# A change to a kernel

A Trainium2 kernel in raw Bass. Each change is traced through the code before it is run; then its result is given, and at the end why.

## The inputs

From the reference program:

~~~python
D_MODEL = 1024
BATCH = 1
SEQ = 256
DEPTH = 2
HEAD_DIM = 64
DIL_PATTERNS = ((128, 1), (512, 4), (2048, 16))
DIL_HEADS = 4
N_DIL_SUB = DIL_HEADS * len(DIL_PATTERNS)
DIL_QKV = N_DIL_SUB * HEAD_DIM
DIL_OUT = DIL_HEADS * HEAD_DIM
DIL_BLOCK = 64
WIN_HALF = 128
WIN_BLOCK = 128
WIN_Q = D_MODEL
WIN_Q_HEADS = WIN_Q // HEAD_DIM
WIN_KV_HEADS = 4
WIN_KV = WIN_KV_HEADS * HEAD_DIM
N_BRANCH = 2
SPLITS = (DIL_QKV, 2 * DIL_QKV, 3 * DIL_QKV,
          3 * DIL_QKV + WIN_Q, 3 * DIL_QKV + WIN_Q + WIN_KV, 3 * DIL_QKV + WIN_Q + 2 * WIN_KV)
IN_COLS = 3 * DIL_QKV + WIN_Q + 2 * WIN_KV + N_BRANCH * D_MODEL
N_EXPERTS = 16
CAPACITY_FACTOR = 2
D_EXPERT = 1024
RMS_EPS = 1e-6
NEG_INF = -1e30
N_MIXERS = 2
EPS = 1e-6
MEM_LEN = 256
MIX_WIDTH = D_MODEL
MEM_HEADS = 4
MEM_HEAD_DIM = 64
MEM_WIDTH = MEM_HEADS * MEM_HEAD_DIM
SEQ_WIDTH = MIX_WIDTH - MEM_WIDTH
A_HEAD_DIM = 64
A_HEADS = SEQ_WIDTH // A_HEAD_DIM
A_KV_RANK = 256
IDX_HEADS = 8
IDX_DIM = 64
Q_BLOCK = 128
def setup_inputs(seed=0):
    out = dict(first_inputs(seed))
    for name, value in second_inputs(seed + 1).items():
        if name != "x":
            out[name + "_2"] = value
    return out
def setup_inputs(seed=0):
    import zlib
    import numpy as np
    out = dict(_drawn_inputs(seed))
    spreads = {}
    factors = {'mem_norm_2': 8.0,
     'ffn_norm_2': 8.0,
     'a_kv_norm_2': 2.77,
     'b_conv_b_2': 9.134,
     'peer_u_2': 2.906,
     'b_d_skip_2': 3.565,
     'b_out_norm_2': 4.943}
    for name, (base, spread) in spreads.items():
        noise = np.random.default_rng([zlib.crc32(name.encode()), seed]).standard_normal(out[name].shape)
        drawn = base * np.exp(spread * noise) if base else spread * noise
        out[name] = __import__('jax').numpy.asarray(drawn.astype(out[name].dtype))
    for name, factor in factors.items():
        out[name] = (out[name] * factor).astype(out[name].dtype)
    return out
~~~

## The kernel

This version passes the check below. Parts that the changes do not touch are left out, as marked.

~~~python
from contextlib import ExitStack
import concourse.bass as bass
from concourse import mybir
F32 = mybir.dt.float32
U32 = mybir.dt.uint32
ALU = mybir.AluOpType
ACT = mybir.ActivationFunctionType
AX_X = mybir.AxisListType.X
P = 128
NEG = -1.0e30
LOW = -3.0e38
PF = {}
# ... lines 13 to 15 left out
    at = 0
# ... lines 17 to 19 left out
        PF[name] = (at, at + n)
        at += n
    PF["all"] = (0, at)
    at = 0
# ... lines 24 to 28 left out
    at = 0
# ... lines 30 to 53 left out
class Lane:
    def __init__(self, e, done, at, in_order):
        self.e, self.done, self.at, self.n, self.in_order, self.met = e, done, at, 0, in_order, {}
    def wait_ge(self, sem, value):
        if value > self.met.get(id(sem), 0):
            self.met[id(sem)] = value
            self.e.wait_ge(sem, value)
    def did(self, inst, *names):
        inst.then_inc(self.done, 1)
        self.n += 1
        for name in names:
            self.at.put(name, self.done, self.n)
        if self.in_order:
            self.wait_ge(self.done, self.n)
    def land(self, inst, sem, count, name=None):
        inst.then_inc(sem, 16)
        count[id(sem)] = count.get(id(sem), 0) + 16
        if name:
            self.at.put(name, sem, count[id(sem)])
# ... lines 73 to 75 left out
    def take(self, name):
        k = self.order.pop(0)
        before, self.held[k] = self.held.get(k), name
        self.order.append(k)
        return k, before
# ... lines 81 to 88 left out
def program(nc, I, out):
    ctx = ExitStack()
    with ctx:
        def sb(name, shape, dt=F32):
# ... lines 93 to 95 left out
        Y = sb("Y", [P, 2, 1024])
        HT = sb("HT", [P, 8, 256])
        wbuf = sb("wbuf", [P, 7, 4096])
        co = sb("co", [P, CO["all"][1]])
        pf = sb("pf", [P, PF["all"][1]])
        X = sb("X", [P, 2, 1024])
# ... lines 102 to 108 left out
        tensor_done, vector_done, scalar_done, pool_done = (sem(n) for n in (
            "tensor_done", "vector_done", "scalar_done", "pool_done"))
        tile_landed = [sem(f"tile_landed{k}") for k in range(7)]
        rows_landed = [sem(f"rows_landed{k}") for k in range(12)]
        near_landed = [sem(f"near_landed{k}") for k in range(2)]
# ... lines 114 to 120 stand in the diff
        place, shape, in_spare = {}, {}, {}
        def C(name):
            return co[:, CO[name][0]:CO[name][1]]
        ident = C("ident")
        def gain(name, c):
            return pf[:, PF[name][0] + c:PF[name][0] + c + 1]
# ... lines 127 to 131 left out
        def small(a, n):
            return sm[:, a:a + n]
        def ps(job):
            return PS[place[job]]
# ... lines 136 to 143 left out
        def drain(steps):
            for _ in steps:
# ... lines 146 to 157 stand in the diff
        GT = arv(7680, 11776, "p (c t) -> p c t", c=16)
        OAT = arv(15622, 16134, "p (c t) -> p c t", c=2)
# ... lines 160 to 164 left out
        HE = HT[:, :, :].rearrange("p c (t e) -> p c e t", e=2)
# ... lines 166 to 169 left out
        def mixer_jobs():
            jobs = []
# ... lines 172 to 185 left out
        def seven(l):
            jobs = [(job, f"w{w}", a) for job, w, kind, a, _ in mixer_jobs()[3:9]]
# ... lines 188 to 276 left out
        PT = arv(2048, 3072, "p (g t) -> p g t", g=4)
        XE = arv(3072, 7168, "p (g c n) -> p g c n", g=4, c=8)
        SI = arv(7168, 9216, "p (k n) -> p k n", k=2)
        AT = arv(9216, 11264, "p (k c n) -> p k c n", k=2, c=8)
        YE = arv(11264, 12288)
# ... lines 282 to 294 left out
        gb = arv(15360, 16384)
# ... lines 296 to 318 left out
        def mem_units(p, l, QM, tiles):
            mx, nm, den = small(208, 8), small(216, 8), small(224, 8)
            us = []
            for hp in range(2):
                for i in range(tiles):
# ... lines 324 to 336 left out
                    last = i == tiles - 1
# ... lines 338 to 429 left out
        def wtile(name):
            k, nk, n = shape[name]
            return wbuf[:, k, 0:nk * n].rearrange("p (k n) -> p k n", k=nk)
        def sync_program(S):
            count, tiles = {}, Ring(7)
            def load_parts(name, src, nk, n):
                k, before = tiles.take(name)
                if before:
                    S.wait_ge(*at[f"{before}.used"])
                shape[name] = (k, nk, n)
                S.land(S.e.dma_start(wbuf[:, k, 0:nk * n], src), tile_landed[k], count, name)
# ... lines 441 to 444 left out
            def table(name, src, n, k, before):
                if before:
                    S.wait_ge(*at[f"{before}.used"])
                S.land(S.e.dma_start(cbuf[:, k, 0:n], src), table_landed[k], count, name)
            def row(name, key):
                a, b = PR[key]
                S.land(S.e.dma_start(gb, I["pr"][0:1, a:b].to_broadcast([P, b - a])), landed["row"], count, name)
            def mixer_tiles(l):
                W = I["w_in"][l]
                def tile_of(j):
                    if j == 0:
                        k, before = tiles.take(f"m{l}.w0")
                        if before:
                            S.wait_ge(*at[f"{before}.used"])
# ... lines 459 to 500 left out
            def expert_tiles(l):
# ... lines 502 to 521 left out
                            else:
                                load_chunk(f"x{l}.{n}{g}.w{c}", W, l, g, c)
# ... lines 524 to 529 stand in the diff
                        S.wait_ge(*at["x1.xe3.1"])
                        S.land(S.e.dma_start(Y[:, :, :], I["mem_2"][0].rearrange("(i p) n -> p i n", p=P)),
                               landed["mem"], count, "mem.in")
                        row("row.final", "final")
                    if l and g > 1:
# ... lines 535 to 541 stand in the diff
            S.land(S.e.dma_start(X[:, 1, :], I["x"][0, 128:256, :]), landed["x1"], count, "x1")
            S.land(S.e.dma_start(pf[:, :], I["pf"]), landed["gains"], count, "gains")
            for l in range(2):
                mixer_tiles(l)
                S.wait_ge(*at[f"m{l}.win.pv7"])
                S.land(S.e.dma_start(ar[:, 13680:13808], I["w_router"][l]), landed["router"], count,
                       f"x{l}.wr")
                if l == 0:
                    S.wait_ge(*at["m0.t11.out"])
# ... lines 551 to 555 left out
            S.wait_ge(*at["x1.tn3.4"])
# ... lines 557 to 573 left out
            S.wait_ge(*at["fin.x1"])
# ... lines 575 to 589 left out
            for hp in range(2, 6):
                S.wait_ge(*at[f"ma1.bm{hp - 2}.used"])
# ... lines 592 to 623 left out
        def tensor_program(T):
            banks = Ring(8)
            def take(job, keep=False):
                k, before = banks.take(job)
                if before:
                    T.wait_ge(*at[f"{before}.out"])
                place[job] = k
                if keep:
                    banks.keep(k)
                return PS[k]
            def release(job):
                banks.release(place[job])
            def mm(o, pairs):
                for n, (l, r) in enumerate(pairs):
                    m = T.e.matmul(o, l, r, start=(n == 0), stop=(n == len(pairs) - 1))
                return m
            def tr(o, i):
                return T.e.transpose(o, i, ident[0:i.shape[0], 0:i.shape[0]])
# ... lines 642 to 686 left out
            def attend(p, units, lag):
                opened = set()
                for k in range(len(units) + lag + 1):
# ... lines 690 to 709 left out
                    if j >= 0 and units[j]["pv"]:
# ... lines 711 to 716 left out
                        for job, po, c0, w, b, i0, v, start, stop, pair in units[j]["pv"]:
# ... lines 718 to 720 left out
                            m = T.e.matmul(ps(job)[po:po + 64, c0:c0 + w], v, block_of(of[pair], b, i0, w),
                                           start=start, stop=stop, tile_position=(0, po))
# ... lines 723 to 725 left out
            def raw(p, i, k, before, src=X):
                T.wait_ge(*at[before])
                b = take(f"{p}.t{i}{k}")
# ... lines 729 to 741 stand in the diff
                T.wait_ge(*at[f"{p}.dg"])
                b = take(f"{p}.rr")
                for i in range(2):
                    m = mm(b[:, 128 * i:128 * i + 128], [(C("ones"), rdiag[:, i, :])])
                T.did(m, f"{p}.rr")
                b = [take(f"{jobs[1]}.{k}") for k in range(2)]
                T.wait_ge(*at[f"{p}.w0b"])
                v = wbuf[:, shape[f"{p}.w0"][0], 2048:4096].rearrange("p (c n) -> p c n", c=8)
                for c in range(8):
                    for k in range(2):
                        m = T.e.matmul(b[k][:, 0:256], v[:, c, 128 * k:128 + 128 * k], rhs[:, c],
                                       start=(c == 0), stop=(c == 7))
                    if c % 2:
                        T.did(m, f"{p}.raw{c // 2}", *([f"{jobs[1]}.0", f"{jobs[1]}.1", *names] if c == 7 else []))
# ... lines 756 to 801 left out
            def project(l, jobs, lag):
                late = None
                for n, (job, w, kind, x, _) in enumerate(jobs):
                    done = [f"m{l}.w{w}.used"] if n + 1 == len(jobs) or jobs[n + 1][1] != w else []
                    if kind in "EM" and job not in ("q0", "q2", "q4"):
# ... lines 807 to 814 left out
                        continue
                    if late:
                        part_two(*late, keep=not lag)
# ... lines 818 to 824 stand in the diff
                    if job == "q4":
                        b = take(f"m{l}.q4")
                        for k in range(2):
                            for c in range(8):
                                if k == 0:
                                    scaled_pair(f"m{l}", c)
                                m = T.e.matmul(b[:, 256 * k:256 * k + 256], v[:, c, 128 * k:128 * k + 128], HE[:, c],
# ... lines 832 to 842 left out
            def gates(l):
                for c in range(16):
                    v = tile(f"m{l}.w{8 + c // 4}")
                    b = take(f"m{l}.g{c}")
                    T.did(mm(b[:, 0:256], [(v[:, d, 128 * (c % 4):128 * (c % 4) + 128], HT[:, d, :]) for d in range(8)]),
                          f"m{l}.g{c}", *([f"m{l}.w{8 + c // 4}.used"] if c % 4 == 3 else []))
# ... lines 849 to 856 stand in the diff
                for c in TS4[:3]:
                    T.wait_ge(*at[f"{p}va{c}.out"])
                side = project(l, jobs[9:], False)
                for _ in attend(f"m{l}.dil", with_bufs(dil_units(l), tb_dil, pb_dil), 2):
# ... lines 861 to 902 left out
            def experts(l, extra):
# ... lines 904 to 953 left out
                def wide(jobs, name, lhs, halves):
                    for job in jobs:
                        take(job)
                    for c in range(8):
# ... lines 958 to 960 left out
                        for n in range(2):
                            for k in range(4):
                                v = expert_rows(f"{name}.w{c}", k)
                                m = T.e.matmul(ps(jobs[n])[32 * k:32 * k + 32, :], lhs(c, k),
                                               v[:, 512 * n:512 * n + 512], start=(c == 0), stop=(c == 7),
                                               tile_position=(0, 32 * k))
# ... lines 967 to 978 left out
                def down(g):
                    wide([f"{p}d{g}.{i}" for i in range(2)], f"{p}d{g}",
                         lambda c, k: AT[:, g % 2, c, 32 * k:32 * k + 32], [f"{p}tn{g}.{c}.out" for c in (0, 4)])
                    for n in range(2):
                        T.wait_ge(*at[f"{p}d{g}.{n}.out"])
                    T.wait_ge(*at[f"{p}pt{g // 2 * 2}.out"])
                    for i in range(2):
                        for n in range(2):
# ... lines 987 to 992 stand in the diff
                    if g == 0:
# ... lines 994 to 996 left out
                    next(extra, None)
# ... lines 998 to 1004 stand in the diff
                job = f"ma.r{half}{i}"
# ... lines 1006 to 1010 left out
                for c in todo:
                    T.wait_ge(*at[f"mm{i}.o.out" if c > 5 else f"ma{i}.os{c // 2}.out"])
# ... lines 1013 to 1015 left out
                if todo and len(given[job]) == 9:
                    T.did(m, job, *([f"ma.wo{half}.used"] if i else []))
                    if given[job][0]:
                        release(job)
            def index_queries():
                v = tile("ma.w2")
# ... lines 1022 to 1029 stand in the diff
                T.wait_ge(*at["ma.dg"])
                b = take("ma.rr")
                T.did(mm(b[:, 0:128], [(C("ones"), rdiag[:, 0, :])]), "ma.rr")
# ... lines 1033 to 1045 left out
            def keys_and_values(i):
# ... lines 1047 to 1051 left out
                proj_N(f"ma{i}.vv1", ukv[:, 2:4], i, 512, 256, *(["ma.ukv.used", "ma1.ct.used"] if i else []), lhs=aCT)
            def index_weights(i):
                T.wait_ge(*at[f"ma{i}.iwt"])
# ... lines 1055 to 1062 stand in the diff
                w3 = tile("ma.w3")
                b = take("ma0.ik")
                for c in range(8):
                    scaled_pair("ma", c)
                    m = T.e.matmul(b[:, 0:128], w3[:, c, 0:128], HT[:, c, 0:128], start=(c == 0), stop=(c == 7))
# ... lines 1068 to 1077 left out
                T.wait_ge(*at["mem.v11.out"])
                T.wait_ge(*at["mem.v10.out"])
# ... lines 1080 to 1085 left out
                w0 = tile("ma.w0")
# ... lines 1087 to 1120 left out
            def first_scores(h):
                T.wait_ge(*at["keys0"])
# ... lines 1123 to 1127 left out
            def prep_first():
                for k in range(2):
                    raw("p0", 0, k, f"ma.r{k}0.out")
                for k in range(2):
                    T.wait_ge(*at[f"p0.t0{k}.out"])
                wq, w0, w1 = tile("p0.wq0"), tile("ma.w0"), tile("ma.w1")
# ... lines 1134 to 1163 left out
            def unit_values(p, u, k):
                T.wait_ge(*at[f"{p}.t{k}.0.out"])
                for job, po, c0, w, b, i0, v, start, stop, _ in u["pv"]:
                    if (po, c0, start) == (0, 0, True):
                        take(job, keep=True)
                    m = T.e.matmul(ps(job)[po:po + 64, c0:c0 + w], v, block_of(u, b, i0, w), start=start, stop=stop,
                                   tile_position=(0, po))
# ... lines 1171 to 1270 left out
                        v = tile(p + "w0")
# ... lines 1272 to 1411 left out
            T.wait_ge(*at["ident"])
# ... lines 1413 to 1421 left out
        def vector_program(V):
            def copy(o, i, *names):
                V.did(V.e.tensor_copy(o, i), *names)
            def tt(o, a, b, op, *names):
                V.did(V.e.tensor_tensor(o, a, b, op), *names)
            def ts(o, i, s1, s2, op0, op1, *names):
                if op1 is None:
                    V.did(V.e.tensor_scalar(o, i, s1, None, op0), *names)
                else:
                    V.did(V.e.tensor_scalar(o, i, s1, s2, op0, op1), *names)
# ... lines 1432 to 1437 left out
            def turned(p, dst):
# ... lines 1439 to 1442 left out
            def mean_a(p, i, n=1024):
                V.wait_ge(*at[f"{p}.ss{i}0"])
                ts(part[:, i:i + 1], sums[:, i, 0:1], 1.0 / n, 1e-6, ALU.mult, ALU.add)
            def mean_b(p, i, n=1024):
                V.wait_ge(*at[f"{p}.ss{i}1"])
                ts(rstd2[:, i:i + 1], sums[:, i, 1:2], 1.0 / n, part[:, i:i + 1], ALU.mult, ALU.add, f"{p}.ms{i}")
            def scaled(p, i, src=X):
                V.wait_ge(*at[f"{p}.r{i}"])
                ts(half_of(Y, i, 0), half_of(src, i, 0), rstd2[:, i:i + 1], None, ALU.mult, None, f"{p}.a{i}")
            def gained_part(p, gname, i, k):
                job, g0 = f"{p}.t{i}{k}", PF[gname][0] + 4 * k
                V.wait_ge(*at[job])
                tt(HT[:, 4 * k:4 * k + 4, 128 * i:128 * i + 128], ps(job)[:, :].rearrange("p (k t) -> p k t", k=4),
                   pf[:, g0:g0 + 4].unsqueeze(2).to_broadcast([P, 4, 128]), ALU.mult, job + ".out")
# ... lines 1457 to 1462 stand in the diff
                V.wait_ge(*at[f"{p}.r0"])
                ts(Y[:, 0, :], src[:, 0, :], rstd2[:, 0:1], None, ALU.mult, None, f"{p}.a0", f"{p}.b0")
                mean_a(p, 1)
                mean_b(p, 1)
                scaled(p, 1, src)
                gained(p, gname)
            def root_rows(p):
                for i in range(2):
                    V.wait_ge(*at[f"{p}.r{i}"])
                    ts(rdiag[:, i, :], ident, rstd2[:, i:i + 1], None, ALU.mult, None, *([f"{p}.dg"] if i else []))
            def scale_turned(p):
                for n in range(4):
                    V.wait_ge(*at[f"{p}.raw{n}"])
                    h = HT[:, 2 * n:2 * n + 2, :]
# ... lines 1477 to 1487 stand in the diff
                copy(rrow_eo.rearrange("p (e t) -> p e t", e=2), ps(p + ".rr")[:, 0:256].rearrange("p (t e) -> p e t", e=2),
                     p + ".rr.out")
                V.wait_ge(*at[p + ".q0"])
                stt(QK[:, 0:2, :], two(ps(p + ".q0")[:, :]), 1.0, rrow_eo.unsqueeze(1).to_broadcast([P, 2, 256]),
                    ALU.mult, ALU.mult, p + ".q0.out")
                scale_turned(p)
                for k in range(2):
                    V.wait_ge(*at[f"{p}.q2.{k}"])
                    stt(QK[:, 2 + k, :], ps(f"{p}.q2.{k}")[:, 0:256], 1.0, rrow_eo, ALU.mult, ALU.mult,
                        f"{p}.q2.{k}.out", *([p + ".q2.out"] if k else []))
                if shape[p + ".sum1"][1]:
                    V.wait_ge(*at[shape[p + ".sum1"][1] + ".used"])
                token_sums(l, token_quarters("q6"), p + ".ts")
            def square(p, i, h):
                x = half_of(X, i, h)
                V.did(V.e.tensor_tensor_reduce(arv(15104, 15616), x, x, 1.0, 0.0, ALU.mult, ALU.add, sums[:, i, h:h + 1]),
                      f"{p}.ss{i}{h}")
# ... lines 1505 to 1626 left out
            def mixer(l):
                p = f"m{l}."
                jobs = mixer_jobs()
                drain(projected(l, jobs[:9], True))
                V.wait_ge(*at["rows"])
                V.wait_ge(*at["consts"])
# ... lines 1633 to 1684 left out
            def memory():
                yield
                V.wait_ge(*at["mem.in"])
                norm("mem", "mem", Y)
                yield
                for l in range(2):
                    V.wait_ge(*at[f"mem.v{l}0"])
                    copy(VM[l][:, 0, :], ps(f"mem.v{l}0")[:, 0:256], f"mem.v{l}0.out")
                    yield
            def experts(l, extra):
                p = f"x{l}."
                m1, s1 = small(16, 2), small(18, 2)
# ... lines 1697 to 1728 left out
                def pick(g, k):
                    job, g0 = f"{p}xe{g}.{k}", PF[f"norm_ffn{l}"][0] + 4 * k
# ... lines 1731 to 1735 left out
                V.wait_ge(*at[f"{p}g0.w5.used"])
# ... lines 1737 to 1746 left out
                def down(g):
                    V.wait_ge(*at[f"{p}d{g}"])
                    copy(YE[:, 0:512], ps(f"{p}d{g}.0")[:, :], f"{p}d{g}.0.out")
# ... lines 1750 to 1759 stand in the diff
                        for m in range(2, 4):
                            pick(m, 0)
                            pick(m, 1)
                        V.wait_ge(*at[p + "pt2"])
                        copy(PT[:, 2:4, :], two(ps(p + "pt2")[:, :]), p + "pt2.out")
                    next(extra, None)
                    if g:
                        down(g - 1)
                    V.wait_ge(*at[f"{p}tn{g}.4"])
# ... lines 1769 to 1790 stand in the diff
                for i in range(2):
                    V.wait_ge(*at[f"fin.r{i}"])
                    stt(X[:, i, :], X[:, i, :], small(14 + i, 1), gb, ALU.mult, ALU.mult, f"fin.x{i}")
# ... lines 1794 to 1803 left out
            def latent_mean(i):
                V.wait_ge(*at[f"mc{i}.ss"])
# ... lines 1806 to 1814 left out
            def mix_a():
                V.wait_ge(*at["ma.rr"])
                copy(rrow[:, 0:128], ps("ma.rr")[:, 0:128], "ma.rr.out")
                for n in range(4):
                    V.wait_ge(*at[f"ma.raw{n}"])
# ... lines 1820 to 1857 left out
            def prep_first():
# ... lines 1859 to 1865 left out
                V.wait_ge(*at["row.ffn20"])
# ... lines 1867 to 1933 left out
            def other_half():
                memory = with_bufs(mem_units("mm1", 0, half(aQM, 1), 1), tb_a[1], pb_a[1])
                heads = with_bufs(a_units(1), tb_a[1], pb_a[1])
                for n in range(64):
# ... lines 1938 to 1957 left out
                    if n == 44:
                        V.wait_ge(*at["row.ffn20b"])
# ... lines 1960 to 2138 left out
            def prep_tile(i):
                p = f"p1{i}"
                for n in range(38, 64):
# ... lines 2142 to 2145 left out
                    if n == 43:
                        V.wait_ge(*at["row.ffn21"])
# ... lines 2148 to 2175 left out
            def final_last():
                Yh, m = [half_of(Y, 1, h) for h in range(2)], small(426, 1)
                collect(1, 1)
                V.wait_ge(*at["row.final2"])
# ... lines 2180 to 2187 left out
            def final_tile(i):
# ... lines 2189 to 2194 left out
                V.wait_ge(*at["row.final2"])
# ... lines 2196 to 2200 left out
            V.wait_ge(*at["x0"])
# ... lines 2202 to 2215 left out
        def scalar_program(A):
            count = {}
            def copy(o, i, *names):
                A.did(A.e.copy(o, i), *names)
            def act(o, i, f, *names, **kw):
                A.did(A.e.activation(o, i, f, **kw), *names)
            def square(p, i, h, src=X):
                act(junk, half_of(src, i, h), ACT.Square, f"{p}.ss{i}{h}", accum_out=sums[:, i, h:h + 1])
# ... lines 2224 to 2226 left out
            def turned(p, dst):
# ... lines 2228 to 2231 left out
            def gained_part(p, gname, i, k):
                job = f"{p}.t{i}{k}"
                A.wait_ge(*at[job])
                for n in range(4):
                    act(HT[:, 4 * k + n, 128 * i:128 * i + 128], ps(job)[:, 128 * n:128 * n + 128], ACT.Copy,
                        *([job + ".out"] if n == 3 else []), scale=gain(gname, 4 * k + n))
# ... lines 2238 to 2267 left out
            def attend(p, units, lag, nt, after=None):
                for k in range(len(units) + lag + 1):
                    yield
                    if k < len(units):
# ... lines 2272 to 2275 left out
                        for gi, g in enumerate(u["soft"]):
                            a0, n = g["cols"]
                            bi, c0, _, tab, _ = g["parts"][0]
# ... lines 2279 to 2282 left out
                            else:
                                act(u["tb"][:, a0:a0 + n], u["tb"][:, a0:a0 + n], ACT.Exp, *names,
                                    bias=g["nm"], scale=u.get("scale", 1.0), accum_out=g["den"])
# ... lines 2286 to 2317 left out
                    ending(l, late)
# ... lines 2319 to 2329 stand in the diff
                for n, _ in enumerate(attend(f"m{l}.dil", with_bufs(dil_units(l), tb_dil, pb_dil), 2, 3)):
                    if n == 0:
                        side = projected(l, jobs[9:])
# ... lines 2333 to 2362 left out
            def memory():
# ... lines 2364 to 2366 left out
                for l in range(2):
                    A.wait_ge(*at[f"mem.k{l}"])
                    copy(KM[l], two(ps(f"mem.k{l}")[:, :]), f"mem.k{l}.out")
                    A.wait_ge(*at[f"mem.v{l}1"])
                    copy(VM[l][:, 1, :], ps(f"mem.v{l}1")[:, 0:256], f"mem.v{l}1.out")
                    yield
            def experts(l, extra):
                p = f"x{l}."
                norm_ffn(f"x{l}", lambda i, h: f"m{l}.r{h}{i}.out")
                m1, s1 = small(16, 2), small(18, 2)
                A.wait_ge(*at[p + "nm1"])
                for i in range(2):
                    act(af[:, i, :], ps(p + "rt")[:, 16 * i:16 * i + 16], ACT.Exp, *([p + "ex"] if i else []),
                        bias=m1[:, i:i + 1], scale=rstd2[:, i:i + 1], accum_out=s1[:, i:i + 1])
# ... lines 2381 to 2390 left out
                        act(SI[:, g % 2, 512 * n:512 * n + 512], ps(f"{p}g{g}.{n}")[:, :], ACT.Silu, f"{p}g{g}.{n}.out")
# ... lines 2392 to 2397 stand in the diff
                        for k in range(2):
                            pick(1, k)
                        A.wait_ge(*at[p + "pt0"])
                        copy(PT[:, 0:2, :], two(ps(p + "pt0")[:, :]), p + "pt0.out")
                    next(extra, None)
                    if g:
# ... lines 2404 to 2419 stand in the diff
                if scale == 1.0:
# ... lines 2421 to 2423 left out
            def latent_square(i, junk):
# ... lines 2425 to 2520 left out
            def unit_exp(p, u, k):
                A.wait_ge(*at[f"{p}.nm{k}"])
                for n, g in enumerate(u["soft"]):
                    a0, w = g["cols"]
                    bi, c0, _, tab, _ = g["parts"][0]
                    v = u["tb"][:, a0:a0 + w]
                    act(v, ps(f"{p}.s{k}.{bi}")[:, c0:c0 + w] if tab is None else v, ACT.Exp,
                        *([f"{p}.s{k}.{bi}.out"] if tab is None else []), *([f"{p}.e{k}"] if n else []),
                        bias=g["nm"], accum_out=g["den"])
# ... lines 2530 to 2578 left out
            def root_row(p):
                A.wait_ge(*at[f"{p}.ms"])
                act(small(425, 1), small(424, 1), ACT.Sqrt, f"{p}.sr")
            def mix_b(i):
                p, k0 = f"b{i}.", PF["conv"][0]
                memory = with_bufs(mem_units(f"b{i}m", 1, bQM, 1), tb_b, pb_b[i])
                def raw(c, m):
                    A.wait_ge(*at[f"{p}x{c}"])
                    A.wait_ge(*at[p + "xr"])
                    x = ps(f"{p}x{c}")
                    copy(bXR[:, c:c + m, 3:131], x[:, 0:128 * m].rearrange("p (k t) -> p k t", k=m))
                    for k in range(m):
                        w = pf[:, k0 + 30 + c + k:k0 + 31 + c + k]
                        act(bXC[:, c + k, :], x[:, 128 * k:128 * k + 128], ACT.Identity, *([f"{p}x{c}.out"] if k + 1 == m else []),
                            scale=w, bias=gain("convb", c + k))
# ... lines 2594 to 2596 left out
                for n in range(38):
# ... lines 2598 to 2630 left out
                    if 18 <= n < 24:
# ... lines 2632 to 2641 left out
                        for k in range(2):
                            h = 2 * hp + k
                            act(bEE[hp % 3][:, k, 128:256], bTM[:, hp % 2, k, :], ACT.Exp, *([f"{p}ex{hp}"] if k else []),
                                bias=b_nac[:, h:h + 1])
                    if n == 28:
                        A.wait_ge(*at[p + "tr"])
# ... lines 2648 to 2652 left out
            def route(l, i, q):
# ... lines 2654 to 2658 left out
                if before:
                    A.wait_ge(*at[before + ".ss"])
# ... lines 2661 to 2738 left out
                yield from prep_tile(i)
# ... lines 2740 to 2746 stand in the diff
            stage(0, 1, None, beside(0), 1)
# ... lines 2748 to 2750 left out
        def pool_program(G):
            count, rows = {}, Ring(12)
# ... lines 2753 to 2757 left out
            def weight_sums(l):
                jobs = seven(l)
                for n, (job, w, a) in enumerate(jobs):
                    p = f"m{l}.{job}"
                    held = shape[f"m{l}.sum{n // 2}"][1] if n < 3 else None
                    if held:
                        G.wait_ge(*at[held + ".used"])
                    if n > 2:
                        G.wait_ge(*at[f"m{l}.{jobs[n - 3][0]}.ps"])
# ... lines 2767 to 2777 left out
            def gather(l, i):
                for j in range(128):
# ... lines 2780 to 2789 left out
                    G.wait_ge(*at[f"{before}.used"])
# ... lines 2791 to 2799 left out
            G.wait_ge(*at["ident"])
# ... lines 2801 to 2826 left out
        at.counting = False
        block = ctx.enter_context(nc.Block())
        @block.sync
        def _(e):
            sync_program(Lane(e, None, at, False))
        @block.gpsimd
        def _(e):
            pool_program(Lane(e, pool_done, at, True))
        @block.scalar
        def _(e):
            scalar_program(Lane(e, scalar_done, at, True))
        @block.vector
        def _(e):
            vector_program(Lane(e, vector_done, at, True))
        @block.tensor
        def _(e):
# ... lines 2843 to 2886 left out
def _arrays(inputs):
# ... lines 2888 to 2892 left out
    def tiles(w, *widths):
        parts, c0 = [], 0
# ... lines 2895 to 2917 left out
    a["peer_w_q_2"] = all_tiles(g["peer_w_q_2"], 512, 512, 512, 512)
# ... lines 2919 to 2924 stand in the diff
          col(g["mix_norm_2"][0]), col(g["mix_norm_2"][1]), col(g["ffn_norm_2"][0]), col(g["ffn_norm_2"][1]),
          col(g["mem_norm_2"]), col(g["b_gate"][0]), col(g["b_gate"][1])]
    pf += [col(g["b_conv_w_2"][0, k]) for k in range(4)]
    pf += [col(g["b_conv_b_2"][0]), col(g["a_kv_norm_2"][0]), col(g["b_out_norm_2"][0])]
    a["pf"] = np.ascontiguousarray(np.concatenate(pf, axis=1))
# ... lines 2930 to 2938 left out
def kernel(**inputs):
# ... lines 2940 to 2943 left out
    arrays, I = {}, {}
    for name, v in _arrays(inputs).items():
        arrays[f"in_{name}"] = v
        I[name] = nc.dram_tensor(f"in_{name}", v.shape, mybir.dt.from_np(v.dtype), kind="ExternalInput").ap()
# ... lines 2948 to 2951 left out
~~~

## The check

Each version is built for the chip and then run in the instruction-level simulator with its race detector on. The run must end, and the outputs must be finite and agree with the reference within bounds. A version can fail by a data race, a semaphore race, a deadlock, NaN or inf, wrong values, a read of memory that it has not written, or a refusal by the build. The simulator fills memory that was never written with NaN and refuses most reads of bytes that still belong to an earlier tile. The race detector takes semaphore waits and drains, with what follows from them, as order. Queue order serves between TensorE's matmuls and transposes, except in the row-tile case below; on another engine it does not order a compute instruction's write after an earlier compute instruction's read, whatever the distance. It also counts as data races, when nothing orders them, two engines on one PSUM bank and 32-partition quadrant, reads included; two matmuls from different row tiles of one tiling mode into one bank and quadrant; and two Pool instructions in which different Q7 cores both read or both write the same 16 partitions, the cores being counted from each operand's start partition. A wait on an engine's compute instruction covers its earlier compute instructions. Most reads of SBUF or PSUM bytes last written under another tensor's name are refused, padding included.

## Change 1, to the kernel above

~~~diff
--- before.py
+++ after.py
@@ -114,7 +114,7 @@
         table_landed = [sem(f"table_landed{k}") for k in range(2)]
         spare_landed = [sem(f"spare_landed{k}") for k in range(4)]
         landed = {n: sem(f"{n}_landed") for n in (
-            "ident", "gains", "consts", "half", "x0", "x1", "rows", "router", "relin", "mem", "bias", "keys0", "keys1", "row")}
+            "ident", "gains", "consts", "half", "x0", "x1", "rows", "router", "relin", "mem", "piece", "bias", "keys0", "keys1", "row")}
         zd_written = sem("zd_written")
         out_written = sem("out_written")
         at = Marks()
@@ -146,12 +146,18 @@
                 pass
         TS4 = (0, 2, 4, 6)
         HALVES = [(i, h) for i in range(2) for h in range(2)]
+        LAST = [(0, 512, 0), (512, 256, 4), (768, 256, 6)]
         rdiag, rrow, rrow_eo = Y[:, 0, 0:256].rearrange("p (i t) -> p i t", i=2), Y[:, 0, 256:512], Y[:, 0, 512:768]
         sums = small(0, 4).rearrange("p (i h) -> p i h", i=2)
         part, rstd2 = small(4, 2), small(8, 2)
+        sums3 = [[small(2 * i + n, 1) if n < 2 else small(432 + i, 1) for n in range(3)] for i in range(2)]
+        sums3y = [[small(428 + 2 * i + n, 1) if n < 2 else small(434 + i, 1) for n in range(3)] for i in range(2)]
         junk = arv(14592, 15104)
         def half_of(v, i, h):
             return v[:, i, 512 * h:512 * h + 512]
+        def part_of(v, i, n):
+            c0, w, _ = LAST[n]
+            return v[:, i, c0:c0 + w]
         QK = arv(0, 5632, "p (c t) -> p c t", c=22)
         VA = arv(5632, 7168, "p (i n) -> p i n", i=2)
         VW = arv(7168, 7680, "p (i n) -> p i n", i=2)
@@ -524,6 +530,18 @@
                 def down(g):
                     for c in range(8):
                         load_chunk(f"x{l}.d{g}.w{c}", "w_expert_down", l, g, c)
+                def last_down():
+                    for _, w, t0 in LAST:
+                        for t in range(t0, t0 + w // 128):
+                            name, src = f"x{l}.d3.w{t}", I["w_expert_down"][l, 3, t]
+                            if t < 7:
+                                load_parts(name, src, 4096 // w, w)
+                                continue
+                            k, before = tiles.take(name)
+                            S.wait_ge(*at[f"{before}.used"])
+                            shape[name] = (k, 4096 // w, w)
+                            S.land(S.e.dma_start(wbuf[:, k, 0:2048], src[:, 0:2048]), landed["piece"], count, name)
+                            S.land(S.e.dma_start(wbuf[:, k, 2048:4096], src[:, 2048:4096]), tile_landed[k], count, name + "b")
                 for g in range(4):
                     gate_up(g)
                     if g == 1 and l:
@@ -535,7 +553,7 @@
                         load(f"mem.w{g - 2}", I["w_mem_kv_2"][g - 2], 0, 8, 512)
                     if g:
                         down(g - 1)
-                down(3)
+                last_down()
             first = CO["nhalf"][1]
             S.land(S.e.dma_start(X[:, 0, :], I["x"][0, 0:128, :]), landed["x0"], count, "x0")
             S.land(S.e.dma_start(co[:, 0:first], I["co"][:, 0:first]), landed["ident"], count, "ident")
@@ -729,13 +747,20 @@
                 for n in range(4):
                     m = tr(b[:, 128 * n:128 * n + 128], src[:, i, 512 * k + 128 * n:512 * k + 128 * n + 128])
                 T.did(m, f"{p}.t{i}{k}")
-            def two_unscaled(p, jobs, v, rhs, *names):
+            def raw_part(p, i, n, before, src):
+                c0, w, _ = LAST[n]
+                T.wait_ge(*at[before])
+                b = take(f"{p}.t{i}{n}")
+                for a in range(0, w, 128):
+                    m = tr(b[:, a:a + 128], src[:, i, c0 + a:c0 + a + 128])
+                T.did(m, f"{p}.t{i}{n}")
+            def two_unscaled(p, jobs, v, rhs, turned, *names):
                 b = take(jobs[0])
                 for k in range(2):
                     for c in range(8):
-                        if k == 0 and c % 4 == 0:
+                        if k == 0 and c in turned:
                             for i in range(2):
-                                T.wait_ge(*at[f"{p}.t{i}{c // 4}.out"])
+                                T.wait_ge(*at[f"{p}.t{i}{turned.index(c)}.out"])
                         m = T.e.matmul(b[:, 256 * k:256 * k + 256], v[:, c, 128 * k:128 * k + 128], rhs[:, c],
                                        start=(c == 0), stop=(c == 7))
                 T.did(m, jobs[0])
@@ -818,7 +843,8 @@
                         late = None
                     v = tile(f"m{l}.w{w}")
                     if job == "q0":
-                        two_unscaled(f"m{l}", (f"m{l}.q0", f"m{l}.q2"), v, HE, f"m{l}.w0.used")
+                        two_unscaled(f"m{l}", (f"m{l}.q0", f"m{l}.q2"), v, HE,
+                                     (0, 4, 6) if l else (0, 4), f"m{l}.w0.used")
                     if job in ("q0", "q2"):
                         yield
                         continue
@@ -849,8 +875,9 @@
                     yield
             def mixer(l):
                 p = f"m{l}."
-                for i, k in HALVES:
-                    raw(f"m{l}", i, k, f"x0.y3.{i}{k}.out" if l else f"x{i}")
+                if l == 0:
+                    for i, k in HALVES:
+                        raw("m0", i, k, f"x{i}")
                 jobs = mixer_jobs()
                 drain(project(l, jobs[:9], True))
                 T.wait_ge(*at["consts"])
@@ -987,6 +1014,38 @@
                             b = take(f"{p}y{g}.{i}{n}")
                             T.did(mm(b[:, :], [(PT[:, g, 128 * i:128 * i + 128], YE[:, 512 * n:512 * n + 512])]),
                                   f"{p}y{g}.{i}{n}")
+                def turn_part(n):
+                    if l:
+                        raw_part("ma", 0, n, f"fin.y0{n}", Y)
+                        return
+                    for i in range(2):
+                        raw_part("m1", i, n, f"x0.y3.{i}{n}.out", X)
+                def last_down():
+                    for n, (c0, w, t0) in enumerate(LAST):
+                        per = 1024 // w
+                        b = take(f"{p}d3.{n}")
+                        for c in range(8):
+                            name, x = f"{p}d3.w{t0 + c // per}", c % per
+                            if n and c == 4:
+                                turn_part(n - 1)
+                            if n == 0 and c % 4 == 0:
+                                T.wait_ge(*at[f"{p}tn3.{c}.out"])
+                            if x == 0:
+                                T.wait_ge(*at[name])
+                            if (n, c) == (2, 6):
+                                T.wait_ge(*at[name + "b"])
+                            v = wtile(name)
+                            for k in range(4):
+                                m = T.e.matmul(b[32 * k:32 * k + 32, 0:w], AT[:, 1, c, 32 * k:32 * k + 32], v[:, 4 * x + k, :],
+                                               start=(c == 0), stop=(c == 7), tile_position=(0, 32 * k))
+                            if x + 1 == per:
+                                T.did(m, f"{name}.used", *([f"{p}d3.{n}"] if c == 7 else []))
+                        T.wait_ge(*at[f"{p}d3.{n}.out"])
+                        T.wait_ge(*at[f"{p}pt2.out"])
+                        for i in range(2):
+                            b = take(f"{p}y3.{i}{n}")
+                            T.did(mm(b[:, 0:w], [(PT[:, 3, 128 * i:128 * i + 128], YE[:, c0:c0 + w])]), f"{p}y3.{i}{n}")
+                    turn_part(2)
                 pick(0)
                 for g in range(4):
                     gate_up(g)
@@ -998,7 +1057,7 @@
                     if g:
                         down(g - 1)
                     turn(g)
-                down(3)
+                last_down()
                 drain(extra)
             given = {}
             def out_product(half, i, chunks, keep=False):
@@ -1022,8 +1081,8 @@
                 b = take("ma0.iq0")
                 for k in range(2):
                     for c in range(8):
-                        if k == 0 and c % 4 == 0:
-                            T.wait_ge(*at[f"ma.t0{c // 4}.out"])
+                        if k == 0 and c in (0, 4, 6):
+                            T.wait_ge(*at[f"ma.t0{(0, 4, 6).index(c)}.out"])
                         m = T.e.matmul(b[:, 128 * k:128 * k + 128], v[:, c, 128 * k:128 * k + 128], HT[:, c, 0:128],
                                        start=(c == 0), stop=(c == 7))
                 T.did(m, "ma0.iq0")
@@ -1055,8 +1114,6 @@
                 b = take(f"ma{i}.iw")
                 T.did(T.e.transpose(b[:, 0:64], aIWT[64:128, 128 * i:128 * i + 128], ident[64:128, 64:128]), f"ma{i}.iw")
             def mix_a():
-                for k in range(2):
-                    raw("ma", 0, k, f"fin.y0{k}", Y)
                 index_queries()
                 for k in range(2):
                     raw("ma", 1, k, f"ma.y1{k}", Y)
@@ -1457,6 +1514,13 @@
             def gained(p, gname):
                 for i, k in ((0, 0), (1, 0), (1, 1)):
                     gained_part(p, gname, i, k)
+            def gained_last(p, gname, i, n):
+                c0, w, _ = LAST[n]
+                job, a, m = f"{p}.t{i}{n}", c0 // 128, w // 128
+                g0 = PF[gname][0] + a
+                V.wait_ge(*at[job])
+                tt(HT[:, a:a + m, 128 * i:128 * i + 128], ps(job)[:, 0:w].rearrange("p (k t) -> p k t", k=m),
+                   pf[:, g0:g0 + m].unsqueeze(2).to_broadcast([P, m, 128]), ALU.mult, job + ".out")
             def norm(p, gname, src=X):
                 mean_a(p, 0)
                 mean_b(p, 0)
@@ -1477,11 +1541,16 @@
                     tt(h, h, rrow.unsqueeze(1).to_broadcast([P, 2, 256]), ALU.mult, f"{p}.ht{n}")
             def first_mixer_norm(l):
                 p = f"m{l}"
-                V.wait_ge(*at["gains"])
-                gained(p, f"norm_mix{l}")
-                for i in range(2):
-                    mean_a(p, i)
-                    mean_b(p, i)
+                if l:
+                    for i in range(2):
+                        V.wait_ge(*at[f"m1.ss{i}2"])
+                        ts(rstd2[:, i:i + 1], sums3[i][2], 1.0 / 1024, part[:, i:i + 1], ALU.mult, ALU.add, f"m1.ms{i}")
+                else:
+                    V.wait_ge(*at["gains"])
+                    gained(p, f"norm_mix{l}")
+                    for i in range(2):
+                        mean_a(p, i)
+                        mean_b(p, i)
                 root_rows(p)
                 V.wait_ge(*at[p + ".rr"])
                 copy(rrow, ps(p + ".rr")[:, 0:256])
@@ -1750,10 +1819,38 @@
                     for i, n in HALVES:
                         V.wait_ge(*at[f"{p}y{g}.{i}{n}"])
                         x = half_of(X, i, n)
-                        tt(x, x, ps(f"{p}y{g}.{i}{n}")[:, :], ALU.add, f"{p}y{g}.{i}{n}.out",
-                           *([p + "end"] if (g, i, n) == (3, 1, 1) else []))
-                        if g == 3 and l:
-                            tt(half_of(Y, i, n), x, gb[:, 512 * n:512 * n + 512], ALU.mult, f"fin.y{i}{n}")
+                        tt(x, x, ps(f"{p}y{g}.{i}{n}")[:, :], ALU.add, f"{p}y{g}.{i}{n}.out")
+                wms, ms1 = small(10, 2), small(12, 2)
+                def part_means(n):
+                    for i in range(2):
+                        m = (ms1 if l else part)[:, i:i + 1]
+                        V.wait_ge(*at[f"fin.x.ss{i}{n}" if l else f"m1.ss{i}{n}"])
+                        ts(m, sums3[i][n], 1.0 / 1024, m if n else 1e-6, ALU.mult, ALU.add)
+                        if l:
+                            w = wms[:, i:i + 1]
+                            V.wait_ge(*at[f"fin.ss{i}{n}"])
+                            ts(w, sums3y[i][n], 1.0 / 1024, w if n else 0.0, ALU.mult, ALU.add)
+                def summed(i, n):
+                    V.wait_ge(*at[f"{p}y3.{i}{n}"])
+                    x = part_of(X, i, n)
+                    tt(x, x, ps(f"{p}y3.{i}{n}")[:, 0:LAST[n][1]], ALU.add, f"{p}y3.{i}{n}.out")
+                def weighted(i, n):
+                    c0, w, _ = LAST[n]
+                    tt(part_of(Y, i, n), part_of(X, i, n), gb[:, c0:c0 + w], ALU.mult, f"fin.y{i}{n}")
+                def last_down():
+                    for n in range(3):
+                        summed(0, n)
+                        if l:
+                            weighted(0, n)
+                            summed(1, n)
+                            gained_last("ma", "mix20", 0, n)
+                            weighted(1, n)
+                        else:
+                            summed(1, n)
+                            for i in range(2):
+                                gained_last("m1", "norm_mix1", i, n)
+                        if n < 2:
+                            part_means(n)
                 for g in range(4):
                     gate_up(g)
                     if g == 0:
@@ -1769,22 +1866,19 @@
                     copy(AT[:, g % 2, 4:8, :], ps(f"{p}tn{g}.4")[:, :].rearrange("p (k n) -> p k n", k=4), f"{p}tn{g}.4.out")
                 if l:
                     V.wait_ge(*at["row.final"])
-                down(3)
+                last_down()
                 if l:
                     return
                 drain(extra)
                 first_mixer_norm(1)
             def row_norms():
                 wms, ms1 = small(10, 2), small(12, 2)
-                gained_part("ma", "mix20", 0, 0)
                 for i in range(2):
                     m, w = ms1[:, i:i + 1], wms[:, i:i + 1]
-                    V.wait_ge(*at[f"fin.x.ss{i}1"])
-                    ts(m, sums[:, i, 0:1], 1.0 / 1024, 1e-6, ALU.mult, ALU.add)
-                    ts(w, small(2 * i + 428, 1), 1.0 / 1024, None, ALU.mult, None)
-                    ts(m, sums[:, i, 1:2], 1.0 / 1024, m, ALU.mult, ALU.add, f"fin.ms{i}")
-                    V.wait_ge(*at[f"fin.ss{i}"])
-                    ts(w, small(2 * i + 429, 1), 1.0 / 1024, w, ALU.mult, ALU.add)
+                    V.wait_ge(*at[f"fin.x.ss{i}2"])
+                    ts(m, sums3[i][2], 1.0 / 1024, m, ALU.mult, ALU.add, f"fin.ms{i}")
+                    V.wait_ge(*at[f"fin.ss{i}2"])
+                    ts(w, sums3y[i][2], 1.0 / 1024, w, ALU.mult, ALU.add)
                     ts(rstd2[:, i:i + 1], m, 1e-6, w, ALU.mult, ALU.add, f"ma.ms{i}")
                 V.wait_ge(*at["ma.r0"])
                 ts(rdiag[:, 0, :], ident, rstd2[:, 0:1], None, ALU.mult, None, "ma.dg")
@@ -2319,11 +2413,11 @@
             def mixer(l):
                 p = f"m{l}."
                 A.wait_ge(*at["gains"])
-                for i, h in HALVES if l else HALVES[2:]:
-                    if (i, h) == (1, 0):
-                        gained_part(f"m{l}", f"norm_mix{l}", 0, 1)
-                    A.wait_ge(*at[f"x0.y3.{i}{h}.out" if l else "x1"])
-                    square(f"m{l}", i, h)
+                if l == 0:
+                    gained_part("m0", "norm_mix0", 0, 1)
+                    A.wait_ge(*at["x1"])
+                    for h in range(2):
+                        square("m0", 1, h)
                 jobs = mixer_jobs()
                 drain(projected(l, jobs[:9]))
                 side = iter(())
@@ -2392,6 +2486,17 @@
                 def down(g):
                     A.wait_ge(*at[f"{p}d{g}"])
                     copy(YE[:, 512:1024], ps(f"{p}d{g}.1")[:, :], f"{p}d{g}.1.out")
+                def last_down():
+                    for n, (c0, w, _) in enumerate(LAST):
+                        A.wait_ge(*at[f"{p}d3.{n}"])
+                        copy(YE[:, c0:c0 + w], ps(f"{p}d3.{n}")[:, 0:w], f"{p}d3.{n}.out")
+                        for i in range(2):
+                            A.wait_ge(*at[f"{p}y3.{i}{n}.out"])
+                            act(junk[:, 0:w], part_of(X, i, n), ACT.Square, f"fin.x.ss{i}{n}" if l else f"m1.ss{i}{n}",
+                                accum_out=sums3[i][n])
+                            if l:
+                                A.wait_ge(*at[f"fin.y{i}{n}"])
+                                act(junk[:, 0:w], part_of(Y, i, n), ACT.Square, f"fin.ss{i}{n}", accum_out=sums3y[i][n])
                 for g in range(4):
                     gate_up(g)
                     if g == 0:
@@ -2404,16 +2509,8 @@
                         down(g - 1)
                     A.wait_ge(*at[f"{p}tn{g}.0"])
                     copy(AT[:, g % 2, 0:4, :], ps(f"{p}tn{g}.0")[:, :].rearrange("p (k n) -> p k n", k=4), f"{p}tn{g}.0.out")
-                down(3)
+                last_down()
                 drain(extra)
-            def row_sums():
-                for i, h in HALVES:
-                    if (i, h) == (1, 0):
-                        gained_part("ma", "mix20", 0, 1)
-                    A.wait_ge(*at[f"x1.y3.{i}{h}.out"])
-                    square("fin.x", i, h)
-                    A.wait_ge(*at[f"fin.y{i}{h}"])
-                    act(junk, half_of(Y, i, h), ACT.Square, *([f"fin.ss{i}"] if h else []), accum_out=small(428 + 2 * i + h, 1))
             def own(job, dst, scale=1.0):
                 A.wait_ge(*at[job])
                 src = ps(job)[:, 0:128 * dst.shape[1]].rearrange("p (k t) -> p k t", k=dst.shape[1])
@@ -2740,7 +2837,6 @@
             for l in range(2):
                 mixer(l)
                 experts(l, memory() if l else rel_tables())
-            row_sums()
             mix_a()
             prep_first()
             stage(0, 0, 1, other_half(), 1)
@@ -2919,6 +3015,11 @@
     for n in ("w_expert_gate", "w_expert_up", "w_expert_down"):
         e = g[n].reshape(2, 4, 4, 8, 128, 1024).transpose(0, 1, 3, 4, 2, 5)
         a[n] = np.ascontiguousarray(e.reshape(2, 4, 8, 128, 4096))
+    last = g["w_expert_down"].reshape(2, 4, 4, 8, 128, 1024)[:, 3].transpose(0, 2, 3, 1, 4)
+    for c0, w, t0 in ((0, 512, 0), (512, 256, 4), (768, 256, 6)):
+        n, per = w // 128, 1024 // w
+        v = last[..., c0:c0 + w].reshape(2, n, per, 128, 4, w).transpose(0, 1, 3, 2, 4, 5)
+        a["w_expert_down"][:, 3, t0:t0 + n] = v.reshape(2, n, 128, 4096)
     def col(v):
         return v.reshape(-1, 128).T
     pf = [col(g["norm_mix"][0]), col(g["norm_mix"][1]), col(g["norm_ffn"][0]), col(g["norm_ffn"][1]),
~~~

### Trace

1. The diff, hunk by hunk.
- New semaphore `landed["piece"]`.
- `LAST` = parts (0,512,0), (512,256,4), (768,256,6); `sums3`, `sums3y` add `small(432..435)`; `part_of`.
- Sync `last_down` loads d3.w0..w7, with w7 in two DMAs.
- Tensor `raw_part`; `two_unscaled` takes `turned`; mixer `raw` only for l=0.
- Tensor `turn_part` and `last_down`: jobs `d3.n`, `y3.in`, `m1.tin`, `ma.t0n`.
- `index_queries` waits at c=0,4,6; `mix_a` drops `raw("ma",0,k)`.
- Vector `gained_last`, a new l=1 branch of `first_mixer_norm`, `part_means`, `summed`, `weighted`, `last_down`; `p+"end"` dropped; `row_norms` uses part 2.
- Scalar mixer trimmed; scalar `last_down`; `row_sums` removed.
- Host relayout of group 3 of `w_expert_down`.

2. Layout. `last` has axes (l, c, p, k, n). For w=512: n=4 tiles, per=2, tile row = (x, k, 512), so `wtile` is [P,8,512] and `v[:, 4*x+k, :]` is chunk c=2·tile+x. For w=256: 2 tiles, per=4, [P,16,256], index 4x+k up to 15. The tensor name `w{t0 + c//per}` gives w0..w3, w4..w5, w6..w7. This agrees with the old `(0,1,3,4,2,5)` ordering of (c, p, k).

3. The split tile w7. The first DMA fills columns 0:2048, that is x=0,1, c=4,5, awaited at c=4 through `at[name]` on `piece`. The second fills 2048:4096, c=6,7, awaited by `(n, c) == (2, 6)`. `piece` goes to 16 in layer 0 and 32 in layer 1, and the layer 1 issue follows slot waits that come after TensorE's wait for 16. `w7.used` fires at c=7, after both halves were awaited, so `tile_landed[k]` holds one DMA in flight. `.used` marks: c=1,3,5,7, then 3,7, then 3,7, which are eight names. With Ring(7), w7 takes w0's slot, freed at n=0, c=1.

4. Three-engine chain, l=0. T emits `d3.0`; A copies YE[0:512]; T emits `y3.00`, `y3.10`; V does `summed(0,0)`, `summed(1,0)`, then waits on `m1.t00`. T makes it in n=1 at c=4 via `turn_part(0)`, which needs only `y3.i0.out`, already given. A squares X part 0 after `y3.i0.out`, then waits `d3.1`. V's `part_means(0)` needs `m1.ss00`, `m1.ss10`, both issued before that wait. At n=2 T ends with `turn_part(2)`, needing `y3.i2.out`. No cycle appears.

5. Same chain, l=1. V order is `summed(0,n)`, `weighted(0,n)`, `summed(1,n)`, `gained_last("ma")`, `weighted(1,n)`. A blocks on `fin.y1n`, which follows `ma.t0n`. T makes `ma.t0n` at c=4 of part n+1 from `fin.y0n` alone, before it waits for `d3.{n+1}.out`. So A is released, squares, and then copies `d3.{n+1}`. This loop opens as well.

6. PSUM ring of 8. For l=0 the takes run d3.0, y00, y10, d3.1, t00, t10, y01, y11, d3.2, t01, t11, y02, y12, t02, t12. d3.2 reuses d3.0's bank, t01 y00's, t11 y10's, y02 d3.1's, y12 t00's, t02 t10's, t12 y01's. Every `.out` is issued without needing the later job; fewer banks through `keep` would shift this, but those lines are left out. The transposes at c=4 go to a bank other than the open `d3.n` group, so its written-bits survive; the Trainium skill, "PSUM — Partial Sum Buffer", limits the clearing to the output's bank and quadrants. The four k groups lie in separate quadrants. Each bank has one reader, and widths are 512 or 256 fp32.

7. YE. Before, V wrote YE[0:512]; now A writes all of it. Are down(2)'s matmul reads of YE ordered first? A waits `d3.0`, a later TensorE instruction, and a wait covers earlier ones. Later parts write disjoint columns.

8. HT written early, l=0. `gained_last("m1")` writes HT[:,0:4] during `last_down`. It waits on `m1.t0n`, a TensorE instruction later than every earlier TensorE read of HT. In l=0 `extra` on the scalar side is `rel_tables()`; its tensor and vector counterparts are left out. `turned=(0,4,6)` waits on t·0, t·1, t·2 at chunks 0, 4, 6, matching a=0,4,6 with m=4,2,2.

9. HT written early, l=1. Does `gained_last("ma", ...)` clobber the memory norm, which `gained(p, gname)` puts in HT? Sync loads `mem.w0` at g=2 and `mem.w1` at g=3, before `down(g-1)` and `last_down`. In the 7-slot ring, `mem.w1` is followed by d2.w0..w7, so d2.w6 waits for `mem.w1.used`. TensorE therefore finishes its matmuls on `mem.w1` before finishing down(2), and so before `ma.t00`. The HT write is behind them.

10. Y and the statistics in l=1. `weighted(0,0)` came at the same program point before (`g == 3 and l`), after `row.final`. `sums3[i][0:2]` alias `sums`; the memory norm's use of `sums`, `part`, `rstd2` precedes the memory projections of step 9. A's accumulator write waits on `y3.in.out`, a later V instruction than those reads. `ms1`, `wms` are now written earlier by V, after V's own in-order work; `small(16..19)` is separate. `rdiag` (Y[:,0,0:256]) is written after `ma.r0`, which follows `ma.ms0`, which follows `fin.ss02`; that covers A's squares of Y[0] parts 0..2. T's `ma.t00` read is covered by V's wait on that job.

11. Values. l=0: part = s0/1024+1e-6, then +s1/1024; `first_mixer_norm(1)` adds s2/1024 after `m1.ss{i}2` and names `m1.ms{i}`. l=1: m builds identically; w starts at s/1024+0.0. `row_norms` adds part 2 behind `fin.x.ss{i}2` and `fin.ss{i}2`. In `ts(m, sums, 1/1024, m, ...)` the output is also the pointer scalar, one element per partition, and the in-order lane waits between ops. `small(432..435)` is written by A before each read; the size of `sm` is left out.

12. Removed blocks. Scalar mixer l=0 lost nothing: old `HALVES[2:]` did `gained_part`, wait `x1`, two squares, the same sequence. For l=1, X's next writer comes after V has awaited `m1.ss{i}2` and `m1.ti2`, covering A's and T's reads. `junk` shares the `ar` arena; A's write moves earlier, but follows `d3.0` and V's `y3.00.out`, past all gate, turn and pick work. Whether rel-table data occupies 14592:15104 is in lines left out. `x{l}.end` has no printed waiter. The names `m1.t·2`, `ma.t02` are new and each has an `.out`. `ma.t10`, `ma.t11` stay with `raw`.

13. Weighing. No fault follows from the printed lines. The riskiest new access is `gained_last("ma", "mix20", 0, 0)` writing HT while memory work could be pending; it is closed by `V.wait_ge(*at[job])` on `ma.t00` together with the ring wait `S.wait_ge(*at[f"{before}.used"])`. The remaining doubts lie in unprinted lines: `junk`, the dropped `end` mark and the size of `sm`. The forecast is a pass.

Verdict before the run: it passes the check (chance of passing: 77 in 100).

### Result

The version passed the check.

## Why change 1 passed

A near version failed with a data race:

~~~text
PsumBankConflict: PSUM bank conflict (core 0): Activation READ(ps7) and the earlier DVE READ(ps7) both use PSUM bank 7, partitions 0-31, and nothing orders them: the earlier instruction is DVE instruction #397 and engine Activation is only synchronized with DVE instructions through #396.
Prior Instruction I-9421 : DVE TensorCopy wait:S[tensor_done]>=290 out=[dt.float32@ar_set+11264:[[16384, 128], [1, 256]]] in=[dt.float32@ps7_set:[[512, 128], [1, 256]]]  update:S[vector_done]++1
Current Instruction I-3358 : ACT TensorCopy wait:S[tensor_done]>=290 out=[dt.float32@ar_set+11520:[[16384, 128], [1, 256]]] in=[dt.float32@ps7_set+256:[[512, 128], [1, 256]]]  update:S[scalar_done]++1
~~~

From that version to this one:

~~~diff
--- before.py
+++ after.py
@@ -1042,5 +1042,4 @@
                                 T.did(m, f"{name}.used", *([f"{p}d3.{n}"] if c == 7 else []))
                         T.wait_ge(*at[f"{p}d3.{n}.out"])
-                        T.wait_ge(*at[f"{p}d3.{n}.out2"])
                         T.wait_ge(*at[f"{p}pt2.out"])
                         for i in range(2):
@@ -1840,7 +1839,5 @@
                     tt(part_of(Y, i, n), part_of(X, i, n), gb[:, c0:c0 + w], ALU.mult, f"fin.y{i}{n}")
                 def last_down():
-                    for n, (c0, w, _) in enumerate(LAST):
-                        V.wait_ge(*at[f"{p}d3.{n}"])
-                        copy(YE[:, c0:c0 + w // 2], ps(f"{p}d3.{n}")[:, 0:w // 2], f"{p}d3.{n}.out")
+                    for n in range(3):
                         summed(0, n)
                         if l:
@@ -2493,5 +2490,5 @@
                     for n, (c0, w, _) in enumerate(LAST):
                         A.wait_ge(*at[f"{p}d3.{n}"])
-                        copy(YE[:, c0 + w // 2:c0 + w], ps(f"{p}d3.{n}")[:, w // 2:w], f"{p}d3.{n}.out2")
+                        copy(YE[:, c0:c0 + w], ps(f"{p}d3.{n}")[:, 0:w], f"{p}d3.{n}.out")
                         for i in range(2):
                             A.wait_ge(*at[f"{p}y3.{i}{n}.out"])
~~~

The place where the near version broke was the evacuation of each new `d3.{n}` bank into YE. The rule stands in the check and in the Trainium skill, "PSUM — Partial Sum Buffer": two engines on one PSUM bank and 32-partition quadrant collide, reads included, even on disjoint columns.

The near version split the copy by columns: VectorE took `[:, 0:w // 2]`, ScalarE `[:, w // 2:w]`. The message shows part n=0, where w=512. I-9421 (DVE) reads 256 columns of `ps7_set` into `ar_set+11264`, the start of YE. I-3358 (ACT) reads `ps7_set+256` into `ar_set+11520`, which is 11264+256. Both wait only on `tensor_done`>=290, and Activation is synchronized with DVE through #396, not #397.

This version gives the bank a single reader: `copy(YE[:, c0:c0 + w], ps(f"{p}d3.{n}")[:, 0:w], f"{p}d3.{n}.out")` on ScalarE. TensorE then waits on that one mark before the `y3` matmuls, and `take` waits on it before reusing the bank.

The unchanged `down(g)` also uses both engines, but on two jobs, `d{g}.0` and `d{g}.1`, each with its own bank from `take`.

That skill page reports status 1004 and mostly wrong data for colliding readers on trn2. Neither version is shown run on the chip.

The trace in hindsight. The forecast was right. Step 6 held the deciding fact, "Each bank has one reader", and step 7 noted that ScalarE now writes all of YE. Step 13 ranked the HT write as riskiest, whereas the near version failed on the shared bank read.

Step 6's reuse order assumed eight free banks, with `keep` left out. Steps 8, 9 and 10 rested on left-out lines: `extra`, the `load` helper and the memory projections on TensorE. In the simulator the pass settles the doubts of steps 11 and 12: the size of `sm`, `junk` against rel-table data, and the dropped `end` mark.

To carry over. When a change regroups how a matmul result leaves PSUM, list the engines that read each bank and quadrant. Two engines reading disjoint columns of one bank and quadrant still need separate banks or quadrants, or an order between them, such as a wait.
